# A change to a kernel

A Trainium2 kernel in raw Bass. Each change is traced through the code before it is run; then its result is given, and at the end why.

## The inputs

From the reference program:

~~~python
D_MODEL = 1024
BATCH = 1
SEQ = 1024
DEPTH = 2
DEC_BATCH = 1
DEC_SEQ = 64
PAST_LEN = 256
CHUNK = 64
QBLOCK = 128
ROPE_THETA = 500000.0
EPS = 1e-6
HEAD_DIM = 64
ROT_DIM = HEAD_DIM // 4
A_HEADS = 8
A_KV_HEADS = 2
IDX_HEADS = 8
IDX_DIM = 32
IDX_ROT = IDX_DIM // 4
TOPK_MAX = 256
B_HEADS = 8
Q_RANK = 256
KV_RANK = 128
B_NOPE = 64
B_ROPE = 32
B_VDIM = 64
C_HEADS = 8
D_HEADS = 8
D_FF = 2816
CONV_W = 3
N_EVEN = (DEPTH + 1) // 2
N_ODD = DEPTH // 2
EVEN_SPLIT = [A_HEADS * HEAD_DIM, A_KV_HEADS * HEAD_DIM, A_KV_HEADS * HEAD_DIM,
              IDX_HEADS * IDX_DIM, IDX_DIM, IDX_HEADS, Q_RANK, KV_RANK, B_ROPE]
ODD_SPLIT = [C_HEADS * HEAD_DIM] * 3 + [C_HEADS] + [D_HEADS * HEAD_DIM] * 3
EVEN_IN = sum(EVEN_SPLIT)
ODD_IN = sum(ODD_SPLIT)
EVEN_MIX = A_HEADS * HEAD_DIM + B_HEADS * B_VDIM
ODD_MIX = (C_HEADS + D_HEADS) * HEAD_DIM
kernel_name = 'hybrid_dsa_mla_fox_stickbreak_convffn_step'
~~~

The reference program's inputs, by name, type and shape:

~~~text
x_prompt: float32 [1, 1024, 1024]
x_sample: float32 [1, 64, 1024]
cache_a_k: float32 [1, 1, 256, 2, 64]
cache_a_v: float32 [1, 1, 256, 2, 64]
cache_a_idx_k: float32 [1, 1, 256, 32]
cache_b_latent: float32 [1, 1, 256, 128]
cache_b_rope: float32 [1, 1, 256, 32]
cache_c_k: float32 [1, 1, 256, 8, 64]
cache_c_v: float32 [1, 1, 256, 8, 64]
cache_c_logf: float32 [1, 1, 256, 8]
cache_d_k: float32 [1, 1, 256, 8, 64]
cache_d_v: float32 [1, 1, 256, 8, 64]
state_ffn_conv: float32 [2, 1, 2, 2816]
g_mix: float32 [2, 1024]
g_ffn: float32 [2, 1024]
g_final: float32 [1024]
w_in_even: float32 [1, 1024, 1480]
g_b_q: float32 [1, 256]
g_b_kv: float32 [1, 128]
w_b_uq: float32 [1, 256, 768]
w_b_ukv: float32 [1, 128, 1024]
w_o_even: float32 [1, 1024, 1024]
w_in_odd: float32 [1, 1024, 3080]
b_forget: float32 [1, 8]
w_o_odd: float32 [1, 1024, 1024]
w_up: float32 [2, 1024, 5632]
w_conv: float32 [2, 3, 2816]
b_conv: float32 [2, 2816]
w_down: float32 [2, 2816, 1024]
~~~

## The kernel

This version passes the check below. Parts that the changes do not touch are left out, as marked.

~~~python
import math
from contextlib import ExitStack
import concourse.bass as bass
from concourse import mybir
F32 = mybir.dt.float32
F32R = mybir.dt.float32r
BF16 = mybir.dt.bfloat16
ALU = mybir.AluOpType
ACT = mybir.ActivationFunctionType
AX_X = mybir.AxisListType.X
ds = bass.ds
P = 128
D = 1024
KD = D // P
SEQ, DEC, PAST = 1024, 64, 256
# ... lines 16 to 22 left out
A_IN, C_IN, D_IN = 1480, 1544, 1536
TOPK_P, TOPK_S = 256, 80
QR, KVR = 256, 128
FF = 2816
NF = FF // P
# ... lines 28 to 31 left out
FROM = 1
class Phase:
    free = []
    last = []
    def __init__(self, nc, name, reset_by="pool"):
        self.nc, self.name, self.ctx, self.sems, self.reset_by = nc, name, ExitStack(), [], reset_by
# ... lines 38 to 41 left out
        Phase.last = self.sems
        return self.ctx.__exit__(*a)
    def sb(self, name, shape, dt=F32):
        return self.ctx.enter_context(self.nc.sbuf_tensor(f"{self.name}_{name}", shape, dt))
    def twin(self, name, shape):
        return twin(self.nc, self.ctx, f"{self.name}_{name}", shape)
    def ps(self, name, shape=(P, 512), dt=F32):
        return self.ctx.enter_context(self.nc.psum_tensor(f"{self.name}_{name}", list(shape), dt))
    def sem(self, name):
        self.sems.append(Phase.free.pop(0))
        return self.sems[-1]
# ... lines 53 to 76 left out
        Phase.last = []
        return self.ctx.enter_context(self.nc.Block())
    @staticmethod
    def provide(nc, ctx):
        Phase.free = [ctx.enter_context(nc.semaphore(f"stage_sem{j}")) for j in range(SEMAPHORES)]
        shared = {x: ctx.enter_context(nc.semaphore(x)) for x in SHARED}
        Phase.unset, Phase.last = Phase.free + list(shared.values()), []
# ... lines 84 to 115 left out
    def __init__(self, ph, nc, consts, x, g_dram):
        self.nc, self.x = nc, x
        self.ident = consts["ident"]
        self.g_dram = g_dram
        self.junk = ph.sb("junk", [P, D], BF16)
        self.hn = ph.sb("hn", [P, D])
        self.gT = ph.sb("gT", [P, KD])
        self.eps = consts["eps"]
        self.stat = ph.sb("stat", [P, 3])
        self.tp = [ph.ps("ht0"), ph.ps("ht1")]
        self.g_in = ph.sem("g_in")
        self.ssq = ph.sem("ssq")
        self.rt = ph.sem("rt")
        self.rinv = ph.sem("rinv")
        self.hn_ready = ph.sem("hn_ready")
        self.ht_ready = ph.sem("ht_ready")
        self.hf_ready = ph.sem("hf_ready")
        self.hi_ready = ph.sem("hi_ready")
        self.lo_ready = ph.sem("lo_ready")
# ... lines 135 to 162 left out
    def dve_scale_g(self, dve, i, lo, n=P):
# ... lines 164 to 177 left out
def three_passes(nc, out, lhs, rhs, first, last, on_top=False):
    (lh, ll), (rh, rl) = lhs, rhs
    nc.tensor.matmul(out, lh, rh, start=first, stop=False, skip_group_check=on_top)
    nc.tensor.matmul(out, lh, rl, start=False, stop=False, skip_group_check=on_top)
    return nc.tensor.matmul(out, ll, rh, start=False, stop=last, skip_group_check=on_top)
# ... lines 183 to 185 left out
FAR = KD - 1
def twin(nc, ctx, name, shape, side="left"):
    raw = ctx.enter_context(nc.sbuf_tensor(name, shape, F32, side=side))
    at = nc.sbuf_top if side == "right" else nc.sbuf_base - 4 * math.prod(shape[1:])
    return raw, nc.alloc_sbuf_tensor_at(f"{name}_r", shape, F32R, offset=at)
class Ahead:
    def __init__(self, shared, name, w_dram, homes, low, late=(), pairs=False, x=None):
        self.w_dram, self.homes, self.low, self.late, self.pairs, self.x = w_dram, homes, low, late, pairs, x
        self.soon = [k for k in range(FAR) if k not in late]
        self.order = self.soon + list(late) + [FAR]
        self.soon_in, self.late_in, self.x_in = (shared[f"{name}_{x}"]
                                        for x in ("soon_in", "late_in", "x_in"))
# ... lines 198 to 201 left out
    def fetch(self, sp, k, home, sem):
        for p, r in self.rows_of(k):
            sp.dma_start(home[p], self.w_dram[r]).then_inc(sem, 16)
# ... lines 205 to 217 left out
def projection(nc, dram, consts, kind, x_src, g_dram, w_dram, dst, out, pre=None):
# ... lines 219 to 226 left out
        sb, sem = ph.sb, ph.sem
        whi = sb("whi", [P, KD, width], F32R)
        wraw, wlo = ph.twin("wlo", [P, KD if pre is None else KD - FAR, width])
        raw_of, low_of = [[w[:, k, :] for k in range(KD if pre is None else KD - FAR)] for w in (wraw, wlo)]
# ... lines 231 to 250 left out
        w_hi, w_lo = sem("w_hi"), sem("w_lo")
# ... lines 252 to 286 left out
        block = ph.block()
        @block.sync
        def _(sp):
            def load_w():
                if pre is not None:
                    pre.fetch(sp, FAR, raw_of[FAR], w_in[0])
                    return
                for g in range(ng):
                    if g == 1:
                        load_cache()
                        load(1)
                    for k in range(KD):
                        c = slice(go[g], go[g] + gw[g])
                        sp.dma_start(raw_of[k][:, c], w_dram[k * P:(k + 1) * P, c]).then_inc(w_in[2 * g + k // 4], 16)
# ... lines 301 to 404 left out
            def high(i, slot):
                if not is_first(i):
                    act.wait_ge(mm_ready, FROM + ng * (i - 1))
                norm.act_hi(act, i, high_of(i, slot), rest_of(i, slot))
# ... lines 409 to 516 left out
            def low(i, slot):
                norm.dve_lo(dve, i, high_of(i, slot), rest_of(i, slot), low_part(i, slot))
# ... lines 519 to 693 left out
TILES = NT + 1
# ... lines 695 to 705 left out
    def __init__(self, order):
        self.order = order
# ... lines 708 to 722 left out
    at, done = {}, 0
    for i in range(len(ALL)):
        n = (2 if i in TWICE else 1) if i <= SEARCH_ENDS else 0
        at[i] = list(range(done, done + n))
# ... lines 727 to 735 left out
        self.of = []
        self.copied_by, self.place = [], []
# ... lines 738 to 756 left out
        return max(j for j, what in self.of[i] if what[0] == "t") + 1
    def copied(self, i, by):
        return max((self.place[j] for j, what in self.of[i] if what[0] == "t" and self.copied_by[j] == by), default=0)
def attention(nc, dram, consts, kind, src, home, fetch=None, soon=None):
# ... lines 761 to 774 left out
        sb, sem = ph.sb, ph.sem
# ... lines 776 to 782 left out
            up = sb("up", [P, n_top], mybir.dt.int32)
# ... lines 784 to 817 left out
        block = ph.block()
# ... lines 819 to 1282 left out
            "spare": sb("top_spare", [P, n])}
# ... lines 1284 to 1289 left out
        sb, sem = ph.sb, ph.sem
# ... lines 1291 to 1295 left out
        block = ph.block()
        qiT, kiT, wi, bias, at, top = (src[x] for x in ("qiT", "kiT", "wi", "bias", "bias_at", "top"))
# ... lines 1298 to 1361 left out
GROUPS = 3 * 32 + 8
# ... lines 1363 to 1366 left out
        sb, sem = ph.sb, ph.sem
# ... lines 1368 to 1373 left out
        high = sb("high", [GROUPS, KEYS], F32R)
        fk, fq = sb("fk", [GROUPS, KEYS], F32R), sb("fq", [GROUPS, TILES * P], F32R)
        place = sb("place", [GROUPS, 4, P], F32R)
# ... lines 1377 to 1379 left out
        filled, grouped, tp_ready, summed, high_done = (sem("filled"), sem("grouped"), sem("tp_ready"), sem("summed"),
                                                        sem("high_done"))
# ... lines 1382 to 1396 left out
        block = ph.block()
# ... lines 1398 to 1497 left out
RING = 4
HALF, QUARTER = TOK // 2, TOK // 4
# ... lines 1500 to 1515 left out
def act_high(nc, act, raw, high, sums, hi, before, batches=range(3)):
# ... lines 1517 to 1521 left out
def dve_low(nc, dve, low, high, sums, hi, lo, j, batches=range(3)):
# ... lines 1523 to 1530 left out
        sb, sem = ph.sb, ph.sem
        whi = sb("whi", [P, KD, D], F32R)
        wraw, wown = ph.twin("wown", [P, D])
        raw_of, low_of = pre.homes + [wraw[:]], pre.low + [wown[:]]
# ... lines 1535 to 1542 left out
        w_in, w_hi, w_lo = sem("w_in"), sem("w_hi"), sem("w_lo")
        tap_in, tap_tp, tap_out = sem("tap_in"), sem("tap_tp"), sem("tap_out")
        half_added = sem("half_added")
        a_hi, a_lo, mm_ready, added = sem("a_hi"), sem("a_lo"), sem("mm_ready"), sem("added")
        up_sums, up_hi, up_lo, folded = sem("up_sums"), sem("up_hi"), sem("up_lo"), sem("folded")
        low, high = nxt["low"], nxt["high"]
        block = ph.block()
# ... lines 1550 to 1553 left out
            def load_x(i):
                if is_last(i):
                    sp.dma_start(xb[i % RING][0:DEC, :], x_src[1]).then_inc(x_in[i % 2], 16)
                else:
                    sp.dma_start(xb[i % RING][:], x_src[0][i * P:(i + 1) * P]).then_inc(x_in[i % 2], 16)
# ... lines 1559 to 1716 left out
def quarter(s, half):
    return half * HALF + s * QUARTER
def gate_columns(t0):
# ... lines 1720 to 1731 stand in the diff
        cv = sb("cv", [P, TOK])
# ... lines 1733 to 1739 stand in the diff
        up_ready, taken, added = sem("up_ready"), sem("taken"), sem("added")
        started, seam, tails = sem("started"), sem("seam"), sem("tails")
        c0_done, c1_done, c2_done, silu_done, a_done = sem("c0"), sem("c1"), sem("c2"), sem("silu"), sem("a_done")
        block = ph.block()
# ... lines 1744 to 1752 left out
        def ready(m, what, s):
            return FROM + 14 * m + 2 * PRODUCTS.index(what) + s + 1
        def taken_of(m, what, s):
            return FROM + 8 * m + 2 * ("c11", "c12", "c22", "c21").index(what) + s + 1
        def added_of(m, what, s):
            return FROM + 6 * m + 2 * ("c11", "c22", "c12").index(what) + s + 1
# ... lines 1759 to 1761 left out
        def _(sp):
            def store(m):
                sp.wait_ge(a_done, FROM + m + 1)
                sp.dma_start(dram["a"][m], U[m % 3][:]).then_inc(a_out[m % 3], 16)
                if m % 2 and m < NF - 2:
                    for j in range(4):
                        sp.wait_ge(pair_summed, FROM + 4 * (m // 2) + j + 1)
                        sp.dma_start(dram["s"][m // 2, j], sums_of[j % 2][:]).then_inc(s_out[j % 2], 16)
            for m in range(1, NF):
                if m >= 2:
                    sp.wait_ge(up_ready, ready(m - 2, "p4", 1))
# ... lines 1773 to 1780 stand in the diff
            t0, t1 = sums_of[0][:], sums_of[1][:]
            for i in range(NG - 1):
# ... lines 1783 to 1790 left out
                pool.wait_ge(s_out[0], FROM + 32 * i + 16)
                pool.wait_ge(pair_summed, FROM + 4 * i + 2)
                g.tensor_tensor(t0, a12, t1, ALU.subtract).then_inc(pair_summed, 1)
# ... lines 1794 to 1799 stand in the diff
            def copy(m, what):
                for s in range(2):
                    of = {"c11": "p1", "c12": "p6", "c22": "p5", "c21": "p4"}[what]
# ... lines 1803 to 1841 left out
            copy(0, "c12")
            high_of("p3")
            copy(0, "c22")
# ... lines 1845 to 1858 stand in the diff
        @block.vector
        def _(dve):
# ... lines 1861 to 1898 left out
            def low_of(what):
                for s in range(2):
                    dve.wait_ge(t_hi, FROM + 2 * PRODUCTS.index(what) + s + 1)
                    v.tensor_tensor(spot(what, s, 1), spot(what, s, 0), moving_high(what, s).bitcast(F32),
                                    ALU.subtract).then_inc(t_lo, 1)
# ... lines 1904 to 1919 left out
            low_of("p4")
            sum_weights(1)
# ... lines 1922 to 1927 stand in the diff
                set_seam(m)
                add(m, "c11")
# ... lines 1930 to 1937 stand in the diff
            keep_tail(NF - 1)
            gated(NF - 1)
        @block.tensor
        def _(pe):
            for m in range(NF):
                for what in PRODUCTS:
                    if m and what in ("p1", "p6", "p7"):
                        pe.wait_ge(lo, FROM + 3 * prepared(m) + ("p1", "p6", "p7").index(what) + 1)
                    for s in range(2):
# ... lines 1947 to 1958 left out
                        for k in range(4):
                            last = three_passes(nc, bank[:, 0:QUARTER], (high[m % 2][:, j, k, :], low[m % 2][1][:, j, k, :]),
# ... lines 1961 to 1969 stand in the diff
def conv_down(nc, dram, consts, layer, first, out, x_next, fetch, spare):
    wdn = dram["w_down"][layer]
# ... lines 1972 to 1987 stand in the diff
        X, Y = ph.ps("X", (P, 4 * 512)), ph.ps("Y", (P, 4 * 512))
        a_out, s_out, tail = first["a_out"], first["s_out"], first["tail"]
        a_in = {x: sem(f"a_in_{x}") for x in PLACES}
        b_in = {x: sem(f"b_in_{x}") for x in ("b11", "b12", "b21", "b22")}
        s_in, x_in, plain_in = sem("s_in"), [sem(f"x_in{j}") for j in range(5)], [sem(f"plain_in{j}") for j in range(4)]
        a_hi, a_lo, w_hi, w_lo, w_lo_pool = sem("a_hi"), sem("a_lo"), sem("w_hi"), sem("w_lo"), sem("w_lo_pool")
        s_hi, s_lo, summed = sem("s_hi"), sem("s_lo"), sem("summed")
        plain_hi, plain_lo = sem("plain_hi"), sem("plain_lo")
        ready, added = sem("ready"), sem("added")
        row_ready, row_added, half_added = sem("row_ready"), sem("row_added"), sem("half_added")
        sample_sum, sample_low, sample_out = sem("sample_sum"), sem("sample_low"), sem("sample_out")
# ... lines 1999 to 2004 left out
        block = ph.block()
        rows = [0, NT] + list(range(1, NT))
        def ready_of(i, what, t=0):
            before = 0
            for x in WORK_ORDER:
# ... lines 2010 to 2016 stand in the diff
                if x == what:
                    break
# ... lines 2019 to 2037 stand in the diff
        def sums_stored(sp, pairs):
            for r in range(2):
                sp.wait_ge(s_out[r], FROM + 32 * pairs)
# ... lines 2041 to 2066 stand in the diff
                a = dram["a"][4 * i:4 * i + tiles].rearrange("c p n -> p c n")
                sp.dma_start(sraw[:, 0:tiles], a[:, :, SEQ:TOK]).then_inc(s_in, 16)
            def load_x(j, t0, n0):
                x = dram["att"][t0 * P:(t0 + 4) * P].rearrange("(t p) n -> p t n", p=P)
                sp.dma_start(xres[:, t0:t0 + 4, n0:n0 + 512], x[:, :, n0:n0 + 512]).then_inc(x_in[j], 16)
            def load_plain(j):
# ... lines 2073 to 2091 stand in the diff
            load_x(2, 4, 512)
            load_a(0, "p3")
# ... lines 2094 to 2101 left out
            for i in range(1, CHUNKS):
# ... lines 2103 to 2109 left out
                for what in ("p5", "p3", "p4"):
                    load_a(i, what)
# ... lines 2112 to 2121 stand in the diff
            load_sample(CHUNKS, 2)
# ... lines 2123 to 2128 stand in the diff
                sp.wait_ge(row_added, FROM + 2)
                sp.dma_start(fetch.x[:], xres[:, 0, :]).then_inc(fetch.x_in, 16)
# ... lines 2131 to 2146 left out
        def _(act):
            s_ = nc.scalar
            def high_w(i, what):
# ... lines 2150 to 2180 stand in the diff
                    act.wait_ge(row_added, FROM + 2 * pos + 2)
                    s_.activation(junk[0:n, :], xres[0:n, t, :], ACT.Square, scale=D ** -0.5,
                                  accum_out=stat[0:n, 0, t:t + 1]).then_inc(ssq, 1)
                    act.wait_ge(ssq, FROM + pos + 1)
                    s_.activation(stat[0:n, 1, t:t + 1], stat[0:n, 0, t:t + 1], ACT.Sqrt,
                                  bias=consts["eps"][0:n]).then_inc(rt, 1)
# ... lines 2187 to 2244 stand in the diff
                    v.tensor_tensor(xs, bank[:, 2 * h:2 * h + 2, :], xs, ALU.add).then_inc(added, 1)
# ... lines 2246 to 2254 left out
            def final(pos, t):
# ... lines 2256 to 2259 left out
                if pos >= 2:
# ... lines 2261 to 2271 stand in the diff
                low(i, "p5")
# ... lines 2273 to 2296 left out
            for pos, t in enumerate(rows):
# ... lines 2298 to 2309 left out
                if pos == 0:
                    xs = xres[0:DEC, NT].rearrange("p (g n) -> p g n", g=2)
                    dve.wait_ge(x_in[4], FROM + 16)
                    dve.wait_ge(sample_sum, FROM + 2)
# ... lines 2314 to 2320 stand in the diff
                        dve.wait_ge(g_in, FROM + 16)
                    final(pos - 1, rows[pos - 1])
            if last_layer:
                final(NT, rows[NT])
# ... lines 2325 to 2339 stand in the diff
                        pe.wait_ge(added, added_of(i - 1, "p4", h))
                    if what == "p2" and i:
                        pe.wait_ge(added, added_of(i - 1, "sz"))
                    if what == "p2" and i == 0 and t == NB - 1:
                        pe.wait_ge(tail_out, FROM + 1)
                    if what == "p5":
                        pe.wait_ge(added, added_of(i, "sy" if t else "sx"))
                    if what in ("p6", "p7", "p3", "p4"):
                        pe.wait_ge(added, added_of(i, {"p6": "p1", "p7": "p6", "p3": "p5", "p4": "p7"}[what], h))
# ... lines 2349 to 2355 stand in the diff
                terms = {"sx": [("p1", 0)], "sy": [("p2", 1)], "sz": [("p5", 0), ("p3", 1)]}[what]
# ... lines 2357 to 2363 left out
                last.then_inc(ready, 1)
            nc.tensor.transpose(Y[0:4 * NF, 3 * 512:3 * 512 + P], tail[:].rearrange("p j c -> p (j c)"), consts["ident"][:]).then_inc(tail_tp, 1)
            for i in range(CHUNKS):
# ... lines 2367 to 2373 stand in the diff
            for pos, t in enumerate(rows):
                for g in range(2):
                    j = 2 * pos + g
                    bank = (X if j % 8 >= 4 else Y)[:, (j % 4) * 512:(j % 4 + 1) * 512]
                    if j < 4:
                        pe.wait_ge(added, added_of(CHUNKS - 1, "sz"))
                    elif j < 8:
                        pe.wait_ge(added, added_of(CHUNKS - 1, "p4", (j - 4) // 2))
# ... lines 2382 to 2393 stand in the diff
        shared = Phase.provide(nc, ctx)
        def sb(name, shape, dt=F32):
            return ctx.enter_context(nc.sbuf_tensor(name, shape, dt))
# ... lines 2397 to 2400 left out
        def tensor(stack, name, shape, dt=F32, side="left"):
            return stack.enter_context(nc.sbuf_tensor(name, shape, dt, side=side))
        def homes(stack, name, width):
            return [[w[:, k, :] for k in range(FAR)] for w in twin(nc, stack, name, [P, FAR, width], side="right")]
# ... lines 2405 to 2411 stand in the diff
        dram["a"] = nc.dram_tensor("scratch_a", (NF, P, TOK), F32, kind="Internal").ap()
        dram["s"] = nc.dram_tensor("scratch_s", (NG - 1, 4, P, 512), F32, kind="Internal").ap()
        x0 = (dram["x_prompt"][0], dram["x_sample"][0])
        x1 = (dram["x1"][0:SEQ], dram["x1"][SEQ:TOK])
        far, wo, ff, up = ExitStack(), ExitStack(), ExitStack(), ExitStack()
# ... lines 2417 to 2447 left out
        soon = twin(nc, far, "wc_soon", [P, FAR - 4, C_IN], side="right")
        wc = [[soon[r][:, k, :] for k in range(FAR - 4)] +
              [m[r][:].rearrange("p k t -> p (k t)")[:, j * C_IN:(j + 1) * C_IN] for m in (mixed_a, mixed_b) for j in range(2)]
              for r in range(2)]
# ... lines 2452 to 2515 left out
    arrays, dram, out = {}, {}, {}
    for name, a in [(n, _np.ascontiguousarray(inputs[n])) for n in _INS] + list(_constants().items()):
        arrays[f"in_{name}_dram"] = a
        dram[name] = nc.dram_tensor(f"in_{name}_dram", a.shape, _mybir.dt.from_np(a.dtype), kind="ExternalInput").ap()
# ... lines 2520 to 2522 left out
        dram[name] = nc.dram_tensor(f"scratch_{name}", shape, F32, kind="Internal").ap()
# ... lines 2524 to 2526 left out
~~~

## The check

Each version is built for the chip and then run in the instruction-level simulator with its race detector on. The run must end, and the outputs must be finite and agree with the reference within bounds. A version can fail by a data race, a semaphore race, a deadlock, NaN or inf, wrong values, a read of memory that it has not written, or a refusal by the build. The simulator fills memory that was never written with NaN and refuses most reads of bytes that still belong to an earlier tile. The race detector takes semaphore waits and drains, with what follows from them, as order. Queue order serves between TensorE's matmuls and transposes, except in the row-tile case below; on another engine it does not order a compute instruction's write after an earlier compute instruction's read, whatever the distance. It also counts as data races, when nothing orders them, two engines on one PSUM bank and 32-partition quadrant, reads included; two matmuls from different row tiles of one tiling mode into one bank and quadrant; and two Pool instructions in which different Q7 cores both read or both write the same 16 partitions, the cores being counted from each operand's start partition. A wait on an engine's compute instruction covers its earlier compute instructions. Most reads of SBUF or PSUM bytes last written under another tensor's name are refused, padding included.

## Change 1, to the kernel above

~~~diff
--- before.py
+++ after.py
@@ -1720,12 +1720,55 @@
     if t0 + QUARTER <= SEQ:
         return [(2 + t0, 0, QUARTER)]
     return [(2 + t0, 0, SEQ - t0), (SEAM + 2, SEQ - t0, DEC)]
+SLOT_BYTES = 4 * 2 * 512
+SUMS_AT = 7 * SLOT_BYTES
+TH_AT = SUMS_AT + 4 * 3 * 4 * HALF
+TH_STEP = 4 * 4 * HALF
+XRES_AT = TH_AT + 3 * TH_STEP
+MAP_BYTES = XRES_AT + 4 * TILES * D
+PLACES = ("p1", "p2", "p6", "p7", "p5", "p3", "p4")
+class Slots:
+    fixed = {"w_lo_p1": 0, "w_hi_p1": SLOT_BYTES, "a_lo_p1": 2 * SLOT_BYTES, "a_hi_p1": 3 * SLOT_BYTES,
+             "w_lo_p2": 4 * SLOT_BYTES, "w_hi_p2": 5 * SLOT_BYTES, "a_lo_p2": 6 * SLOT_BYTES, "a_hi_p2": TH_AT,
+             "b11": TH_AT + SLOT_BYTES, "b12": TH_AT + TH_STEP, "b22": TH_AT + TH_STEP + SLOT_BYTES,
+             "t1": TH_AT + 2 * TH_STEP, "w_lo_p6": TH_AT + 2 * TH_STEP + SLOT_BYTES,
+             "w_hi_p6": SUMS_AT, "a_lo_p6": SUMS_AT + SLOT_BYTES, "a_hi_p6": SUMS_AT + 2 * SLOT_BYTES,
+             "b21": SUMS_AT + 3 * SLOT_BYTES, "w_lo_p5": SUMS_AT + 2 * TH_STEP, "w_hi_p5": SUMS_AT + 2 * TH_STEP + SLOT_BYTES}
+    def __init__(self, nc, layer, base):
+        self.nc, self.layer, self.base, self.made = nc, layer, base, {}
+        for name, at in self.fixed.items():
+            self.place(name, base + at)
+        self.xres = nc.alloc_sbuf_tensor_at(f"xres{layer}", [P, TILES, D], F32, offset=base + XRES_AT)
+    def place(self, name, at):
+        self.made[name] = [self.nc.alloc_sbuf_tensor_at(f"{name}{x}{self.layer}", [P, 2, 512], dt, offset=at)
+                           for x, dt in (("_f", F32), ("_r", F32R))]
+    def raw(self, name):
+        return self.made[name][0][:]
+    def split(self, name):
+        return self.made[name][1][:]
+    def high(self, name):
+        return self.made[name][1][:].bitcast(F32)
+def w_block(dram, layer, i, name):
+    k, n = divmod(("b11", "b12", "b21", "b22").index(name), 2)
+    w = dram["w_down"][layer][4 * i * P:4 * (i + 1) * P].rearrange("(q k p) n -> p q k n", k=2, p=P)
+    return w[:, :, k, n * 512:(n + 1) * 512]
+def a_block(dram, i, what):
+    if what in ("p1", "p2", "p4"):
+        k, t0 = {"p1": (0, 0), "p2": (1, 0), "p4": (1, 512)}[what]
+        return dram["a"][4 * i:4 * (i + 1)].rearrange("(q k) p n -> p q k n", k=2)[:, :, k, t0:t0 + 512]
+    return dram["s"][2 * i:2 * i + 2].rearrange("q j p n -> p q j n")[:, :, ("p5", "p6", "p3", "p7").index(what)]
 def conv_up(nc, dram, consts, layer, hT, first):
     with Phase(nc, f"up_{layer}") as ph:
         sb, sem = ph.sb, ph.sem
+        assert nc.sbuf_base == first["base"] + TH_AT
+        th = sb("th", [P, 7, 4, HALF], F32R)
         low = [first["low"], ph.twin("low1", [P, 7, 4, P])]
         high = [first["high"], sb("high1", [P, 7, 4, P], F32R)]
-        th = sb("th", [P, 7, 4, HALF], F32R)
+        slots = Slots(nc, layer, first["base"])
+        first["slots"] = slots
+        soon_in = {x: sem(f"soon_{x}") for x in ("w_p1", "a_p1", "w_p2", "a_p2", "b11", "b12", "b22", "a_p6", "b21", "x0", "x1")}
+        soon_hi, soon_lo, soon_sum, soon_pool = sem("soon_hi"), sem("soon_lo"), sem("soon_sum"), sem("soon_pool")
+        SOON = ("w_p1", "a_p1", "w_p2", "a_p2", "w_p6", "a_p6")
         G = [sb(f"G{s}", [P, CW]) for s in range(2)]
         U = [sb(f"U{s}", [P, TOK]) for s in range(3)]
         sums_of = [sb(f"sum{s}", [P, 512]) for s in range(2)]
@@ -1733,7 +1776,10 @@
         tap, st = first["taps"]
         tail, a_out, s_out = first["tail"], first["a_out"], first["s_out"]
         pair_summed = sem("pair_summed")
-        banks = {x: [[ph.ps(f"{x}{s}{j}") for j in range(2)] for s in range(2)] for x in "xy"}
+        banks = {"x": [], "y": []}
+        for s in range(2):
+            for x in "xy":
+                banks[x].append([ph.ps(f"{x}{s}{j}") for j in range(2)])
         raw_in = [sem("raw_in0"), sem("raw_in1")]
         sums, hi, lo = sem("sums"), sem("hi"), sem("lo")
         t_hi, t_lo = sem("t_hi"), sem("t_lo")
@@ -1773,8 +1819,30 @@
                 load_up(sp, dram, layer, m, low[m % 2], raw_in[m % 2])
                 if m >= 2:
                     store(m - 2)
-            for m in (NF - 2, NF - 1):
-                store(m)
+            def load_soon(name, what, block, of):
+                sp.wait_ge(up_ready, ready(*of))
+                sp.dma_start(slots.raw(name), block).then_inc(soon_in[what], 16)
+            for r in range(3):
+                sp.wait_ge(a_out[r], FROM + 16)
+            for r in range(2):
+                sp.wait_ge(s_out[r], FROM + 64)
+            load_soon("w_lo_p1", "w_p1", w_block(dram, layer, 0, "b11"), (NF - 2, "p4", 1))
+            load_soon("a_lo_p1", "a_p1", a_block(dram, 0, "p1"), (NF - 2, "p4", 1))
+            load_soon("w_lo_p2", "w_p2", w_block(dram, layer, 0, "b21"), (NF - 2, "p4", 1))
+            load_soon("a_lo_p2", "a_p2", a_block(dram, 0, "p2"), (NF - 2, "p4", 1))
+            load_soon("b11", "b11", w_block(dram, layer, 0, "b11"), (NF - 1, "p1", 1))
+            load_soon("b12", "b12", w_block(dram, layer, 0, "b12"), (NF - 1, "p2", 1))
+            load_soon("b22", "b22", w_block(dram, layer, 0, "b22"), (NF - 1, "p2", 1))
+            store(NF - 2)
+            load_soon("a_lo_p6", "a_p6", a_block(dram, 0, "p6"), (NF - 1, "p5", 1))
+            load_soon("b21", "b21", w_block(dram, layer, 0, "b21"), (NF - 1, "p5", 1))
+            for j, what in enumerate(("p5", "p7")):
+                sp.wait_ge(up_ready, ready(NF - 1, what, 1))
+                sp.dma_start(slots.xres[:, 2 * j:2 * j + 2, :],
+                             dram["att"][2 * j * P:(2 * j + 2) * P].rearrange("(t p) n -> p t n", p=P)).then_inc(soon_in[f"x{j}"], 16)
+            store(NF - 1)
+            for what in ("b21", "x0", "x1"):
+                sp.wait_ge(soon_in[what], FROM + 16)
         @block.gpsimd
         def _(pool):
             g = nc.gpsimd
@@ -1794,6 +1862,15 @@
                 pool.wait_ge(s_out[1], FROM + 32 * i + 16)
                 pool.wait_ge(pair_summed, FROM + 4 * i + 3)
                 g.tensor_tensor(t1, a11, a21, ALU.subtract).then_inc(pair_summed, 1)
+            pool.wait_ge(soon_in["b11"], FROM + 16)
+            pool.wait_ge(soon_in["b12"], FROM + 16)
+            pool.wait_ge(up_ready, ready(NF - 1, "p6", 1))
+            g.tensor_tensor(slots.raw("t1"), slots.raw("b12"), slots.raw("b11"), ALU.subtract).then_inc(soon_sum, 1)
+            pool.wait_ge(soon_in["b22"], FROM + 16)
+            pool.wait_ge(soon_sum, FROM + 1)
+            g.tensor_tensor(slots.raw("b11"), slots.raw("b22"), slots.raw("t1"), ALU.subtract).then_inc(soon_sum, 1)
+            pool.wait_ge(soon_hi, FROM + 5)
+            g.tensor_tensor(slots.split("w_lo_p6"), slots.raw("b11"), slots.high("w_hi_p6"), ALU.subtract).then_inc(soon_pool, 1)
         @block.scalar
         def _(act):
             s_ = nc.scalar
@@ -1845,14 +1922,31 @@
             high_of("p4")
             weights(1, range(3))
             copy(0, "c21")
+            def soon(what):
+                if what == "w_p6":
+                    act.wait_ge(soon_sum, FROM + 2)
+                else:
+                    act.wait_ge(soon_in[what], FROM + 16)
+                if what in ("a_p2", "w_p6"):
+                    act.wait_ge(up_ready, ready(NF - 1, "p1" if what == "a_p2" else "p5", 1))
+                of = "b11" if what == "w_p6" else what[0] + "_lo" + what[1:]
+                s_.activation(slots.split(what[0] + "_hi" + what[1:]), slots.raw(of), ACT.Copy).then_inc(soon_hi, 1)
             for m in range(1, NF):
                 first_tap(m - 1)
                 copy(m, "c11")
                 silu(m - 1)
                 copy(m, "c12")
                 weights(m + 1, (0, 1))
+                if m == NF - 1:
+                    soon("w_p1")
+                    soon("a_p1")
+                    soon("w_p2")
+                    soon("a_p2")
                 copy(m, "c22")
                 weights(m + 1, (2,))
+                if m == NF - 1:
+                    soon("w_p6")
+                    soon("a_p6")
                 copy(m, "c21")
             first_tap(NF - 1)
             silu(NF - 1)
@@ -1922,6 +2016,10 @@
             weights(1, (0, 1))
             add(0, "c12")
             weights(1, (2,))
+            def soon(what):
+                dve.wait_ge(soon_hi, FROM + SOON.index(what) + 1)
+                lo, hi = what[0] + "_lo" + what[1:], what[0] + "_hi" + what[1:]
+                v.tensor_tensor(slots.split(lo), slots.raw(lo), slots.high(hi), ALU.subtract).then_inc(soon_lo, 1)
             for m in range(1, NF):
                 taps(m - 1)
                 keep_tail(m - 1)
@@ -1930,8 +2028,15 @@
                 gated(m - 1)
                 sum_weights(m + 1)
                 weights(m + 1, (0,))
+                if m == NF - 1:
+                    soon("w_p1")
+                    soon("a_p1")
                 add(m, "c22")
                 weights(m + 1, (1,))
+                if m == NF - 1:
+                    soon("w_p2")
+                    soon("a_p2")
+                    soon("a_p6")
                 add(m, "c12")
                 weights(m + 1, (2,))
             taps(NF - 1)
@@ -1961,9 +2066,16 @@
                                                 (moving_high(what, s)[:, k, :], spot(what, s, 1)[:, k, :]),
                                                 what in ("p1", "p2", "p5") and k == 0, k == 3, True)
                         last.then_inc(up_ready, 1)
+            pe.wait_ge(soon_lo, FROM + 2)
+            pe.wait_ge(taken, taken_of(NF - 2, "c21", 1))
+            pe.wait_ge(added, added_of(NF - 2, "c12", 1))
+            for t, bank in enumerate(banks["x"][0] + banks["y"][0]):
+                c = slice(t * P, (t + 1) * P)
+                for q in range(2):
+                    three_passes(nc, bank[:], (slots.split("a_hi_p1")[:, q, c], slots.split("a_lo_p1")[:, q, c]),
+                                 (slots.split("w_hi_p1")[:, q], slots.split("w_lo_p1")[:, q]), q == 0, q == 1, True)
 CHUNKS = (NG - 1) // 2
 WORK_ORDER = ("p1", "p2", "sx", "sy", "p6", "p5", "p7", "p3", "sz", "p4")
-PLACES = ("p1", "p2", "p6", "p7", "p5", "p3", "p4")
 NB = 4
 def prepared_order(i):
     return ("p1", "p2", "p6", "p5", "p7", "p3", "p4") if i == 0 else PLACES
@@ -1972,16 +2084,17 @@
     last_layer = x_next is None
     with Phase(nc, f"dn_{layer}") as ph:
         sb, sem = ph.sb, ph.sem
-        xres = sb("xres", [P, TILES, D])
-        alow = ph.twin("alow", [P, 7, 2, 512])
-        ahigh = sb("ahigh", [P, 7, 2, 512], F32R)
-        wlow = ph.twin("wlow", [P, 4, 2, 512])
-        whigh = sb("whigh", [P, 7, 2, 512], F32R)
-        if spare is None:
-            wmore, raw = sb("wmore", [P, 3, 2, 512], F32R), sb("raw", [P, 5, 2, 512])
-        else:
-            raw = nc.alloc_sbuf_tensor_at(f"raw{layer}", [P, 5, 2, 512], F32, offset=spare)
-            wmore = nc.alloc_sbuf_tensor_at(f"wmore{layer}", [P, 3, 2, 512], F32R, offset=spare + 20 * 1024)
+        assert nc.sbuf_base == first["base"]
+        sb("map", [P, MAP_BYTES // 4])
+        slots = first["slots"]
+        xres = slots.xres
+        more = [f"{x}_{y}_{what}" for what in ("p3", "p4") for x in "aw" for y in ("lo", "hi")]
+        if spare is not None:
+            for j, name in enumerate(more):
+                slots.place(name, spare + j * SLOT_BYTES)
+        for name in ["a_lo_p5", "a_hi_p5"] + [f"{x}_{y}_p7" for x in "aw" for y in ("lo", "hi")] + (more if spare is None else []):
+            sb(name, [P, 2, 512])
+            slots.place(name, nc.sbuf_base - SLOT_BYTES)
         sraw, stk = sb("sraw", [P, 4, DEC]), sb("stk", [P, 4, P], F32R)
         sacc = sb("sacc", [P, 3, 512])
         rowbuf = sb("rowbuf", [P, P])
@@ -2010,7 +2123,7 @@
                 if x == what:
                     break
                 before += 1 if x[0] == "s" else NB
-            return FROM + (7 * NB + 3) * i + before + t + 1
+            return FROM + (7 * NB + 3) * i + before + t + 1 - 1 * NB
         def added_of(i, what, half=0):
             before = 0
             for x in WORK_ORDER:
@@ -2019,19 +2132,20 @@
                 before += 1 if x[0] == "s" else 2
             return FROM + 17 * i + before + half + 1
         def split_of(i, what):
-            return FROM + 7 * i + prepared_order(i).index(what) + 1
+            return FROM + 7 * i + prepared_order(i).index(what) + 1 - 3
         def pool_split_of(i, what):
-            return FROM + 5 * i + prepared_order(i)[2:].index(what) + 1
+            return FROM + 5 * i + prepared_order(i)[2:].index(what) + 1 - 1
         def free_after(i, what):
             return ready_of(i, {"p1": "sy", "p2": "sy", "p5": "sz", "p3": "sz"}[what]) if what in ("p1", "p2", "p5", "p3") \
                 else ready_of(i, what, NB - 1)
-        def place(what):
-            return PLACES.index(what)
+        def sum_of(i, what):
+            return FROM + 4 * i + ("p5", "p6", "p7", "p4").index(what) + 1 - 2
+        def low_of(i, what):
+            return FROM + 2 * i + ("p1", "p2").index(what) + 1 - 2
+        def loaded(i, what):
+            return FROM + 16 * (i if what in ("p1", "p2", "p6", "b11", "b12", "b21", "b22") else i + 1)
         def w_source(what):
-            return raw[:, {"p1": 0, "p2": 2, "p6": 0, "p5": 4, "p7": 1, "p3": 3, "p4": 2}[what]]
-        def w_low(what):
-            j = place(what)
-            return wlow[1][:, j] if j < 4 else wmore[:, j - 4]
+            return slots.raw({"p1": "b11", "p2": "b21", "p6": "b11", "p5": "t1", "p7": "b12", "p3": "b22", "p4": "b21"}[what])
         def a_stored(sp, tiles):
             for r in range(3):
                 sp.wait_ge(a_out[r], FROM + 16 * len(range(r, tiles, 3)))
@@ -2041,26 +2155,15 @@
         @block.sync
         def _(sp):
             def load_w(i, name):
-                j = ("b11", "b12", "b21", "b22").index(name)
-                k, n = divmod(j, 2)
-                if i:
-                    if name == "b11":
-                        sp.wait_ge(summed, FROM + 4 * i)
-                    else:
-                        sp.wait_ge(w_lo_pool, pool_split_of(i - 1, {"b12": "p7", "b22": "p3", "b21": "p4"}[name]))
-                w = wdn[4 * i * P:4 * (i + 1) * P].rearrange("(q k p) n -> p q k n", k=2, p=P)
-                sp.dma_start(raw[:, j], w[:, :, k, n * 512:(n + 1) * 512]).then_inc(b_in[name], 16)
+                if name == "b11":
+                    sp.wait_ge(summed, sum_of(i - 1, "p4"))
+                else:
+                    sp.wait_ge(w_lo_pool, pool_split_of(i - 1, {"b12": "p7", "b22": "p3", "b21": "p4"}[name]))
+                sp.dma_start(slots.raw(name), w_block(dram, layer, i, name)).then_inc(b_in[name], 16)
             def load_a(i, what):
                 if i:
                     sp.wait_ge(ready, free_after(i - 1, what))
-                to = alow[0][:, place(what)]
-                if what in ("p1", "p2", "p4"):
-                    k, t0 = {"p1": (0, 0), "p2": (1, 0), "p4": (1, 512)}[what]
-                    a = dram["a"][4 * i:4 * (i + 1)].rearrange("(q k) p n -> p q k n", k=2)[:, :, k, t0:t0 + 512]
-                else:
-                    j = ("p5", "p6", "p3", "p7").index(what)
-                    a = dram["s"][2 * i:2 * i + 2].rearrange("q j p n -> p q j n")[:, :, j]
-                sp.dma_start(to, a).then_inc(a_in[what], 16)
+                sp.dma_start(slots.raw(f"a_lo_{what}"), a_block(dram, i, what)).then_inc(a_in[what], 16)
             def load_sample(i, tiles=4):
                 if i:
                     sp.wait_ge(ready, ready_of(i - 1, "sz"))
@@ -2073,19 +2176,8 @@
                 sp.wait_ge(ready, free_after(CHUNKS - 1, PLACES[j]))
                 n, k = divmod(j, 2)
                 rows_w = wdn[(NF - 2 + k) * P:(NF - 1 + k) * P, n * 512:(n + 1) * 512]
-                sp.dma_start(wlow[0][:, j, 0], rows_w).then_inc(plain_in[j], 16)
-                sp.dma_start(alow[0][:, j, 0], dram["a"][NF - 2 + k][:, n * 512:(n + 1) * 512]).then_inc(plain_in[j], 16)
-            load_w(0, "b11")
-            a_stored(sp, 4)
-            sums_stored(sp, 2)
-            load_a(0, "p1")
-            load_w(0, "b12")
-            load_w(0, "b21")
-            load_a(0, "p2")
-            load_w(0, "b22")
-            load_x(0, 0, 0)
-            load_a(0, "p6")
-            load_x(1, 0, 512)
+                sp.dma_start(slots.raw(f"w_lo_{PLACES[j]}")[:, 0], rows_w).then_inc(plain_in[j], 16)
+                sp.dma_start(slots.raw(f"a_lo_{PLACES[j]}")[:, 0], dram["a"][NF - 2 + k][:, n * 512:(n + 1) * 512]).then_inc(plain_in[j], 16)
             load_sample(0)
             load_a(0, "p5")
             load_a(0, "p7")
@@ -2112,10 +2204,6 @@
                 if i == 1 and fetch is not None:
                     for k in range(FAR - 4):
                         fetch.fetch(sp, k, fetch.homes[k], fetch.soon_in)
-            if fetch is not None:
-                sp.wait_ge(w_lo_pool, pool_split_of(CHUNKS - 1, "p4"))
-                for k in (FAR - 4, FAR - 3):
-                    fetch.fetch(sp, k, fetch.homes[k], fetch.soon_in)
             a_stored(sp, NF)
             for j in range(4):
                 load_plain(j)
@@ -2123,6 +2211,9 @@
             if last_layer:
                 sp.dma_start(g_final[:], dram["g_final"].unsqueeze(0).to_broadcast([P, D])).then_inc(g_in, 16)
             if fetch is not None:
+                sp.wait_ge(ready, ready_of(CHUNKS - 1, "sz"))
+                for k in (FAR - 4, FAR - 3):
+                    fetch.fetch(sp, k, fetch.homes[k], fetch.soon_in)
                 sp.wait_ge(ready, ready_of(CHUNKS - 1, "p4", NB - 1))
                 for k in (FAR - 2, FAR - 1):
                     fetch.fetch(sp, k, fetch.homes[k], fetch.soon_in)
@@ -2150,31 +2241,34 @@
                 if i:
                     act.wait_ge(ready, free_after(i - 1, what))
                 if what in ("p1", "p2", "p3"):
-                    act.wait_ge(b_in[{"p1": "b11", "p2": "b21", "p3": "b22"}[what]], FROM + 16 * (i + 1))
-                else:
-                    act.wait_ge(summed, FROM + 4 * i + ("p5", "p6", "p7", "p4").index(what) + 1)
-                s_.activation(whigh[:, place(what)], w_source(what), ACT.Copy).then_inc(w_hi, 1)
+                    name = {"p1": "b11", "p2": "b21", "p3": "b22"}[what]
+                    act.wait_ge(b_in[name], loaded(i, name))
+                elif sum_of(i, what) > FROM:
+                    act.wait_ge(summed, sum_of(i, what))
+                s_.activation(slots.split(f"w_hi_{what}"), w_source(what), ACT.Copy).then_inc(w_hi, 1)
             def high_a(i, what):
-                act.wait_ge(a_in[what], FROM + 16 * (i + 1))
-                j = place(what)
-                s_.activation(ahigh[:, j], alow[0][:, j], ACT.Copy).then_inc(a_hi, 1)
+                act.wait_ge(a_in[what], loaded(i, what))
+                s_.activation(slots.split(f"a_hi_{what}"), slots.raw(f"a_lo_{what}"), ACT.Copy).then_inc(a_hi, 1)
             def high_sample(i, tiles=4):
                 act.wait_ge(s_in, FROM + 16 * (i + 1))
                 s_.activation(stk[:, 0:tiles, 0:DEC], sraw[:, 0:tiles], ACT.Copy).then_inc(s_hi, 1)
             for i in range(CHUNKS):
-                for what in prepared_order(i):
+                if i == 0:
+                    high_sample(0)
+                for what in prepared_order(i)[0 if i else 3:]:
                     high_w(i, what)
                     high_a(i, what)
-                    if what == ("p7" if i else "p6"):
+                    if i and what == "p7":
                         high_sample(i)
             for j in range(4):
                 act.wait_ge(plain_in[j], FROM + 32)
-                s_.activation(whigh[:, j, 0], wlow[0][:, j, 0], ACT.Copy).then_inc(plain_hi, 1)
-                s_.activation(ahigh[:, j, 0], alow[0][:, j, 0], ACT.Copy).then_inc(plain_hi, 1)
+                for x in "wa":
+                    s_.activation(slots.split(f"{x}_hi_{PLACES[j]}")[:, 0], slots.raw(f"{x}_lo_{PLACES[j]}")[:, 0],
+                                  ACT.Copy).then_inc(plain_hi, 1)
             high_sample(CHUNKS, 2)
             s_.preload_act_table_set("sqrt_and_others")
             act.wait_ge(sample_sum, FROM + 2)
-            s_.activation(alow[0][0:DEC, place("p5")], sacc[DEC:P, 1:3], ACT.Copy).then_inc(sample_low, 1)
+            s_.activation(slots.raw("a_lo_p5")[0:DEC], sacc[DEC:P, 1:3], ACT.Copy).then_inc(sample_low, 1)
             if last_layer:
                 for pos, t in enumerate(rows):
                     n = queries(t)
@@ -2187,58 +2281,59 @@
         @block.gpsimd
         def _(pool):
             g = nc.gpsimd
-            b11, b12, b21, b22, t1 = (raw[:, j] for j in range(5))
+            b11, b12, b21, b22, t1 = (slots.raw(name) for name in ("b11", "b12", "b21", "b22", "t1"))
             def low_w(i, what):
                 pool.wait_ge(w_hi, split_of(i, what))
-                g.tensor_tensor(w_low(what), w_source(what), whigh[:, place(what)].bitcast(F32),
+                g.tensor_tensor(slots.split(f"w_lo_{what}"), w_source(what), slots.high(f"w_hi_{what}"),
                                 ALU.subtract).then_inc(w_lo_pool, 1)
             for i in range(CHUNKS):
                 order = prepared_order(i)
-                pool.wait_ge(b_in["b11"], FROM + 16 * (i + 1))
-                pool.wait_ge(b_in["b12"], FROM + 16 * (i + 1))
                 if i:
+                    pool.wait_ge(b_in["b11"], loaded(i, "b11"))
+                    pool.wait_ge(b_in["b12"], loaded(i, "b12"))
                     pool.wait_ge(w_lo_pool, pool_split_of(i - 1, "p5"))
-                g.tensor_tensor(t1, b12, b11, ALU.subtract).then_inc(summed, 1)
-                pool.wait_ge(b_in["b22"], FROM + 16 * (i + 1))
-                pool.wait_ge(w_lo, FROM + 2 * i + 1)
-                pool.wait_ge(summed, FROM + 4 * i + 1)
-                g.tensor_tensor(b11, b22, t1, ALU.subtract).then_inc(summed, 1)
-                low_w(i, "p6")
+                    g.tensor_tensor(t1, b12, b11, ALU.subtract).then_inc(summed, 1)
+                    pool.wait_ge(b_in["b22"], loaded(i, "b22"))
+                    pool.wait_ge(w_lo, low_of(i, "p1"))
+                    pool.wait_ge(summed, sum_of(i, "p5"))
+                    g.tensor_tensor(b11, b22, t1, ALU.subtract).then_inc(summed, 1)
+                    low_w(i, "p6")
                 g.tensor_tensor(b12, b22, b12, ALU.subtract).then_inc(summed, 1)
                 low_w(i, order[3])
                 low_w(i, order[4])
                 low_w(i, "p3")
-                pool.wait_ge(b_in["b21"], FROM + 16 * (i + 1))
-                pool.wait_ge(w_lo, FROM + 2 * i + 2)
-                pool.wait_ge(summed, FROM + 4 * i + 2)
+                if i:
+                    pool.wait_ge(b_in["b21"], loaded(i, "b21"))
+                    pool.wait_ge(w_lo, low_of(i, "p2"))
+                    pool.wait_ge(summed, sum_of(i, "p6"))
                 g.tensor_tensor(b21, b21, b11, ALU.subtract).then_inc(summed, 1)
                 low_w(i, "p4")
         @block.vector
         def _(dve):
             v = nc.vector
             def low(i, what):
-                j = place(what)
-                dve.wait_ge(a_hi, split_of(i, what))
-                v.tensor_tensor(alow[1][:, j], alow[0][:, j], ahigh[:, j].bitcast(F32), ALU.subtract).then_inc(a_lo, 1)
-                if what in ("p1", "p2"):
-                    dve.wait_ge(w_hi, split_of(i, what))
-                    v.tensor_tensor(w_low(what), w_source(what), whigh[:, j].bitcast(F32), ALU.subtract).then_inc(w_lo, 1)
+                for x, hi, lo in (("a", a_hi, a_lo), ("w", w_hi, w_lo)) if what in ("p1", "p2") else (("a", a_hi, a_lo),):
+                    dve.wait_ge(hi, split_of(i, what))
+                    of = slots.raw(f"a_lo_{what}") if x == "a" else w_source(what)
+                    v.tensor_tensor(slots.split(f"{x}_lo_{what}"), of, slots.high(f"{x}_hi_{what}"), ALU.subtract).then_inc(lo, 1)
             def low_sample(i, tiles=4):
                 dve.wait_ge(s_hi, FROM + i + 1)
                 v.tensor_tensor(stk[:, 0:tiles, DEC:P], sraw[:, 0:tiles], stk[:, 0:tiles, 0:DEC].bitcast(F32),
                                 ALU.subtract).then_inc(s_lo, 1)
             def low_plain(j):
                 dve.wait_ge(plain_hi, FROM + 2 * j + 2)
-                v.tensor_tensor(wlow[1][:, j, 0], wlow[0][:, j, 0], whigh[:, j, 0].bitcast(F32), ALU.subtract).then_inc(plain_lo, 1)
-                v.tensor_tensor(alow[1][:, j, 0], alow[0][:, j, 0], ahigh[:, j, 0].bitcast(F32), ALU.subtract).then_inc(plain_lo, 1)
+                for x in "wa":
+                    lo, hi = f"{x}_lo_{PLACES[j]}", f"{x}_hi_{PLACES[j]}"
+                    v.tensor_tensor(slots.split(lo)[:, 0], slots.raw(lo)[:, 0], slots.high(hi)[:, 0], ALU.subtract).then_inc(plain_lo, 1)
             def add(i, what):
                 bank = (X if what in ("p1", "p6", "p7", "p4") else Y)[:].rearrange("p (t n) -> p t n", t=NB)
                 t0, n0, j = {"p1": (0, 0, 0), "p2": (0, 0, 0), "p6": (0, 512, 1), "p3": (0, 512, 1),
                              "p5": (4, 512, 2), "p7": (4, 512, 2), "p4": (4, 0, 3)}[what]
-                if i == 0:
+                if i == 0 and j >= 2:
                     dve.wait_ge(x_in[j], FROM + 16)
                 for h in range(2):
-                    dve.wait_ge(ready, ready_of(i, what, 2 * h + 1))
+                    if ready_of(i, what, 2 * h + 1) > FROM:
+                        dve.wait_ge(ready, ready_of(i, what, 2 * h + 1))
                     if what in ("p2", "p3", "p7"):
                         dve.wait_ge(added, added_of(i, {"p2": "p1", "p3": "p6", "p7": "p5"}[what], h))
                     xs = xres[:, t0 + 2 * h:t0 + 2 * h + 2, n0:n0 + 512]
@@ -2261,11 +2356,8 @@
                     dve.wait_ge(x_out[pos % 2], FROM + 16 * (pos // 2))
                 v.scalar_tensor_tensor(y[0:n, pos % 2, :], xres[0:n, t, :], stat[0:n, 2, t:t + 1], g_final[0:n, :], ALU.mult,
                                        ALU.mult).then_inc(y_ready, 1)
-            low(0, "p1")
-            low(0, "p2")
             dve.wait_ge(tail_tp, FROM + 1)
             v.tensor_copy(rowbuf[0:4 * NF, 0:P], Y[0:4 * NF, 3 * 512:3 * 512 + P]).then_inc(tail_out, 1)
-            low(0, "p6")
             for i in range(CHUNKS):
                 add(i, "p1")
                 low_sample(i)
@@ -2314,7 +2406,7 @@
                     v.tensor_tensor(xs, sacc[0:DEC, 1:3], xs, ALU.add).then_inc(sample_out, 1)
                     dve.wait_ge(sample_low, FROM + 1)
                     dve.wait_ge(sample_out, FROM + 1)
-                    v.tensor_tensor(xs, alow[0][0:DEC, place("p5")], xs, ALU.add).then_inc(sample_out, 1)
+                    v.tensor_tensor(xs, slots.raw("a_lo_p5")[0:DEC], xs, ALU.add).then_inc(sample_out, 1)
                     dve.wait_ge(sample_out, FROM + 2)
                 if last_layer and pos:
                     if pos == 1:
@@ -2325,15 +2417,15 @@
         @block.tensor
         def _(pe):
             def operands(what, q):
-                j = place(what)
-                return whigh[:, j, q, :], w_low(what)[:, q, :]
+                return slots.split(f"w_hi_{what}")[:, q, :], slots.split(f"w_lo_{what}")[:, q, :]
             def product(i, what):
                 bank = X if what in ("p1", "p6", "p7", "p4") else Y
-                pe.wait_ge(a_lo, split_of(i, what))
-                if what in ("p1", "p2"):
-                    pe.wait_ge(w_lo, FROM + 2 * i + ("p1", "p2").index(what) + 1)
-                else:
-                    pe.wait_ge(w_lo_pool, pool_split_of(i, what))
+                if i or what not in ("p2", "p6"):
+                    pe.wait_ge(a_lo, split_of(i, what))
+                    if what in ("p1", "p2"):
+                        pe.wait_ge(w_lo, low_of(i, what))
+                    else:
+                        pe.wait_ge(w_lo_pool, pool_split_of(i, what))
                 for t in range(NB):
                     h = t // 2
                     if what == "p1" and i:
@@ -2349,7 +2441,7 @@
                     c = slice(t * P, (t + 1) * P)
                     for q in range(2):
                         last = three_passes(nc, bank[:, t * 512:(t + 1) * 512],
-                                            (ahigh[:, place(what), q, c], alow[1][:, place(what), q, c]),
+                                            (slots.split(f"a_hi_{what}")[:, q, c], slots.split(f"a_lo_{what}")[:, q, c]),
                                             operands(what, q), what in ("p1", "p2", "p5") and q == 0, q == 1, True)
                     last.then_inc(ready, 1)
             def sample(i, what):
@@ -2367,7 +2459,7 @@
                 for what in WORK_ORDER:
                     if what[0] == "s":
                         sample(i, what)
-                    else:
+                    elif i or what not in ("p1",):
                         product(i, what)
             pe.wait_ge(plain_lo, FROM + 8)
             pe.wait_ge(s_lo, FROM + CHUNKS + 1)
@@ -2382,12 +2474,13 @@
                     else:
                         pe.wait_ge(row_added, FROM + j - 7)
                     for c in range(2):
-                        wc = (whigh[:, 2 * g + c, 0, :], wlow[1][:, 2 * g + c, 0, :])
+                        wc = tuple(slots.split(f"w_{x}_{PLACES[2 * g + c]}")[:, 0, :] for x in ("hi", "lo"))
                         if t == NT:
                             last = stacked_passes(nc, bank, stk[:, c, :], wc, c == 0, c == 1)
                         else:
                             ac, q = 2 * (t // 4) + c, slice((t % 4) * P, (t % 4 + 1) * P)
-                            last = three_passes(nc, bank, (ahigh[:, ac, 0, q], alow[1][:, ac, 0, q]), wc, c == 0, c == 1)
+                            of = tuple(slots.split(f"a_{x}_{PLACES[ac]}")[:, 0, q] for x in ("hi", "lo"))
+                            last = three_passes(nc, bank, of, wc, c == 0, c == 1)
                     last.then_inc(row_ready, 1)
 def hybrid_step(nc, dram, out):
     with ExitStack() as ctx:
@@ -2405,7 +2498,7 @@
         def ffn_state(layer):
             return {"taps": [tensor(ff, f"tap{layer}", [P, 4 * NF]), tensor(ff, f"st{layer}", [P, 2 * NF])],
                     "tail": tensor(ff, f"tail{layer}", [P, 4, NF]),
-                    "low": twin(nc, up, f"low{layer}", [P, 7, 4, P]), "high": tensor(up, f"high{layer}", [P, 7, 4, P], F32R),
+                    "base": nc.sbuf_base, "low": twin(nc, up, f"low{layer}", [P, 7, 4, P]), "high": tensor(up, f"high{layer}", [P, 7, 4, P], F32R),
                     "sums": twin(nc, up, f"sums{layer}", [P, 3, 4, HALF]),
                     "raw_in": shared[f"raw_in{layer}"], "a_out": [shared[f"a_out{layer}{s}"] for s in range(3)],
                     "s_out": [shared[f"s_out{layer}{s}"] for s in range(2)]}
~~~

### Trace

1. Inventory, in diff order.
- Slot map: `SLOT_BYTES`, `SUMS_AT`, `TH_AT`, `XRES_AT`, and `Slots`, which makes an `_f` and an `_r` tensor per slot plus `xres`.
- `conv_up`: `th` moves first, new `soon_*` semaphores appear, and the PSUM banks are allocated as x0, y0, x1, y1.
- sync: early loads of chunk 0 weights and activations, and of `xres` tiles 0 to 3.
- Pool, scalar, vector: splits for p1, p2 and p6.
- PE: chunk 0 product p1 into `banks["x"][0] + banks["y"][0]`.
- `conv_down`: slots replace `alow`, `ahigh`, `wlow`, `whigh`, `raw`, `wmore`; counts shift; the first loads, splits and product p1 are removed; two fetches move.
- `ffn_state`: adds `base`.

2. Map in bytes. `low` and `high` take 7*4*128*4 = 14336 each, so `SUMS_AT` = 28672. The sums take 3*4*544*4 = 26112, so `TH_AT` = 54784, and `TH_STEP` = 8704. `XRES_AT` = 80896, the start of th[3]. `xres` takes 36864, giving `MAP_BYTES` = 117760. The dictionary evaluates `base` after the taps and tail and before `low`, so both asserts fit, as far as the printed allocations show. Fixed slots 0 to 6 end at 28672, and `w_hi_p5` ends at SUMS_AT+25600, below 26112. No two fixed slots overlap.

3. Down-phase space. The old set was 36864+28672+28672+16384+28672 = 139264 bytes, the new one 117760+6*4096 = 142336. Both add 32768 without `spare`. Growth is 3072 bytes; the other allocations are left out, so the total cannot be formed.

4. Do early writes hit live bytes? NF = 22, so m = 20 uses set 0 and m = 21 uses `low1`/`high1`. The first four loads wait for `(NF - 2, "p4", 1)`, the last reader of set 0. `b11` in th[0] waits for p1 of m = 21; `b12` and `b22` in th[1] wait for p2; Pool's `t1` in th[2] waits for p6. ACT's `a_hi_p2` in th[0] waits for p1. `xres` 0:2 is 8192 bytes in th[3], loaded after p5; 2:4 runs from 89088 to 97280, through the end of th[3] into th[4], after p7. This matches an order p1, p2, p6, p5, p7; the `PRODUCTS` line is left out. The writes into sums[0] and sums[1] wait for p5; the mapping in `spot` is also left out.

5. Are the scratch reads ordered? `a_block(dram, 0, "p1")` and `a_block(dram, 0, "p2")` together read tiles 0 to 3 of a[0:4]. Tile 3 is the second store on `a_out[0]`, yet the wait is only `FROM + 16`, where `a_stored(sp, 4)` asked for 32. Is this a DRAM race? The load also waits for `up_ready` of m = 20. U[0] is rewritten for m = 6, 9 and later, and its writer must follow the store's completion or the DMA's read of U[0] would race. PE at m = 20 follows those writers through `taken` and `added`. The order follows transitively, though the U wait itself is not printed. The sums have `FROM + 64`: two pairs, two stores per semaphore per pair, so exactly covered.

6. Can the early work deadlock? ACT's order is w_p1, a_p1, w_p2, a_p2, w_p6, a_p6, identical to `SOON`. `soon("w_p6")` needs `soon_sum` 2, from p6 and three loads, and up_ready of p5; ACT has already issued the c11, c12 and c22 copies. `soon("a_p6")` needs the load behind `store(NF - 2)`, whose `a_done` comes from `gated(m - 1)`, earlier on DVE. DVE's `soon("a_p6")` comes after `add(m, "c22")`. Pool's `soon_hi` FROM+5 is w_p6. No cycle is visible.

7. Shifted counts in the down phase. The first p2 block's t = 0 must be FROM+1: before = 4, so 4+1-4 = 1. `split_of(0,"p5")` = 3+1-3 = 1. `pool_split_of(0,"p5")` = 1+1-1 = 1. `sum_of(0,"p7")` = 3-2 = 1 and p4 gives 2. `low_of(1,"p1")` = 2+1-2 = 1. `loaded(1,"b11")` is FROM+16, the first down-phase load, and `loaded(0,"p5")` is also FROM+16. For i = 4, p1's split is FROM+28+1-3, after four later PLACES entries of chunk 0 and 21 of chunks 1 to 3: 25 splits before it, so 26 agrees.

8. Removed waits. Pool at i = 0 uses b12, b22, b21 and b11 with no wait. The up phase waits for b11, b12 and b22 on Pool and for b21 on sync, so the block end carries the order if it joins the engines. `x_in[0]` and `x_in[1]` are replaced by the waits for `x0` and `x1`. `load_w(1, "b11")` waits for FROM+2, after the `b21 - b11` read. These close.

9. Names in SBUF. `slots.xres` is the object written by the early DMA and read later. `raw("b11")`, `split("a_hi_p6")` and `split("w_lo_p6")` are likewise shared through `first["slots"]`. The `map` tensor is never written. The residual reads `a_lo_p5` under the `_f` name ACT wrote. No name changes under a read.

10. Moved fetch. FAR-4 and FAR-3 now wait for `sz` of the last chunk. By the place order, the first four spare slots (16384 bytes) belong to p3, which `sz` frees; the two homes take 2*1544*4 = 12352 bytes. Where `spare` points is left out.

11. PSUM across the phases. PE writes chunk 0's p1 under the up tensors x00, x01, y00, y01. Its waits `taken_of(NF - 2, "c21", 1)` and `added_of(NF - 2, "c12", 1)` order it after the earlier readers, and the new order puts those tensors on banks 0 to 3. The down phase then makes fresh tensors: `X, Y = ph.ps("X", ...), ph.ps("Y", ...)`, X on banks 0 to 3 if allocation restarts at 0. The silicon keeps both data and written-bits, so the physical values would survive.

12. Who writes X under the name X before its first read? `elif i or what not in ("p1",)` skips p1 at i = 0, and `add(0, "p1")` does `v.tensor_tensor(xs, bank[:, 2 * h:2 * h + 2, :], xs, ALU.add)` with bank = X. Its ready numbers are FROM-2 and FROM+0, so no ready wait is made. The down-phase PSUM writers that can come ahead of it are the tail transpose and p2, both into Y. p6 on X waits for this very add. Thus the add reads bytes last written as the up tensors; the check refuses such a read and names no PSUM exemption. Unlike `xres`, nothing hands the PSUM handle over.

13. Weighing. Counts, slot lifetimes and SBUF names close; the DRAM wait of step 5 closes through U reuse. The one fault met on every schedule is the read of X in `add(0, "p1")`, under a name that never wrote it. The doubt is whether name ownership is tracked in PSUM as in SBUF. The forecast is a refused read at the start of the first down phase.

Verdict before the run: it reads memory that it has not written, or goes out of bounds (chance of passing: 42 in 100).

### Result

The version read memory that it had not written, or went out of bounds.

~~~text
RuntimeError: Attempt to read data for psum tensor dn_0_X (id: 36) accessed memory that's potentially conflicting with
  - up_0_x00 (line 49, 
~~~

## Trying a fix

Step 12 found this: `dn_0_X` (id 36) is read where `up_0_x00` wrote; line 49, where the message is cut, is the allocation in `ps`. The repair needs one tensor for the product in both phases, because chunk 0's p6 also accumulates there.

~~~diff
--- before.py
+++ after.py
@@ -1777,8 +1777,10 @@
         tail, a_out, s_out = first["tail"], first["a_out"], first["s_out"]
         pair_summed = sem("pair_summed")
-        banks = {"x": [], "y": []}
-        for s in range(2):
-            for x in "xy":
-                banks[x].append([ph.ps(f"{x}{s}{j}") for j in range(2)])
+        first["hold"] = ExitStack()
+        first["X"] = first["hold"].enter_context(nc.psum_tensor(f"X{layer}", [P, 4 * 512], F32))
+        held = [first["X"][:, j * 512:(j + 1) * 512] for j in range(4)]
+        banks = {"x": [held[0:2]], "y": [held[2:4]]}
+        for x in "xy":
+            banks[x].append([ph.ps(f"{x}1{j}") for j in range(2)])
         raw_in = [sem("raw_in0"), sem("raw_in1")]
         sums, hi, lo = sem("sums"), sem("hi"), sem("lo")
@@ -2099,5 +2101,6 @@
         sacc = sb("sacc", [P, 3, 512])
         rowbuf = sb("rowbuf", [P, P])
-        X, Y = ph.ps("X", (P, 4 * 512)), ph.ps("Y", (P, 4 * 512))
+        ph.ctx.enter_context(first["hold"])
+        X, Y = first["X"], ph.ps("Y", (P, 4 * 512))
         a_out, s_out, tail = first["a_out"], first["s_out"], first["tail"]
         a_in = {x: sem(f"a_in_{x}") for x in PLACES}
~~~

`X{layer}` now stays allocated from the up phase to the end of the down phase, so chunk 0's p1, its add and p6 use one name. The total stays at eight banks, and Y is released before X. Left-out lines that use `banks` must accept slices instead of tensors, and another phase between the two would lack banks. A later fault in the down phase may also have been hidden. Passing is more likely than not. Chance of passing: 75 in 100.

The patched version passed the check.

The patched version passed, so one tensor for X in both phases satisfies the check; it was not run on a chip. The products keep their places in program order and likely their banks, so the patch mainly quiets the check. The whole early p1 stays. It gives up four PSUM banks between the phases. The forecast's "would lack banks" is too strong: four would remain free. That left-out lines accept slices was guessed; they did.

## Why change 1 failed

The deciding rule is the check's own: most reads of bytes last written under another tensor's name are refused, and the run shows that PSUM is included. Before the change, PE computed chunk 0's p1 inside the down phase, into the same X that `add(0, "p1")` read after a `ready` wait, so writer and reader shared a name.

On a chip the result would likely be the same sums (not run). The PSUM page of the Trainium skill says that data and bits belong to physical PSUM and persist, and x00, x01, y00, y01 are allocated in X's order. The overlap with x00 is in the message; the full bank match is inferred. Only the checker objects.

The trace in hindsight. The forecast was right. Step 12 decided it, and its ready values recount to FROM-2 and FROM+0. The result settles step 13's doubt: ownership by name is enforced in PSUM too. Steps 4, 5 and 11 rested on left-out lines (`PRODUCTS`, `spot`, the wait before U is reused, which bank set PE picks), and step 10 on the unseen place of `spare`. Step 8 leaned on the block end joining the engines. The patched version keeps all of these places, step 5's wait of `FROM + 16` included, and its simulator pass reported no race there; that settles nothing about a chip.

To carry over. When a write moves into an earlier phase and its reader stays in a later one, check that both use the same tensor, in SBUF or in PSUM, and that no other tensor is written on its bytes in between. Most reads through a fresh tensor of bytes last written under another name are refused even where the values would survive.
